# A change to a kernel

A Trainium2 kernel in raw Bass. Each change is traced through the code before it is run; then its result is given, and at the end why.

## The inputs

From the reference program:

~~~python
D_MODEL = 1024
BATCH = 1
SEQ = 512
DEPTH = 1
DEC_BATCH = 1
DEC_SEQ = 32
PAST_LEN = 512
CHUNK = 64
MIX_WIDTH = D_MODEL
WIDTH_A = MIX_WIDTH // 2
WIDTH_B = MIX_WIDTH - WIDTH_A
IN_COLS = 3 * WIDTH_A + 2 * WIDTH_B
CONV_A = 3
CONV_B = 31
N_KEYS = 128
N_EXPERTS = N_KEYS * N_KEYS
PEER_HEADS = 8
PEER_TOPK = 16
D_KEY = 128
PEER_BLOCK = 128
EPS = 1e-6
kernel_name = 'hymba_style_conv_hybrid_peer_stream_step'
_drawn_inputs = setup_inputs
def setup_inputs(seed: int = 0) -> dict:
    key = jax.random.key(seed)
    ks = jax.random.split(key, 20)
    f32 = jnp.float32
    def nrm(k, shape, scale):
        return jax.random.normal(k, shape, f32) * scale
    def gain(k, shape):
        return 1.0 + 0.05 * jax.random.normal(k, shape, f32)
    return {
        'x_prompt': nrm(ks[0], (BATCH, SEQ, D_MODEL), 1.0),
        'x_sample': nrm(ks[1], (DEC_BATCH, DEC_SEQ, D_MODEL), 1.0),
        'cache_conv_a': nrm(ks[2], (DEPTH, DEC_BATCH, CONV_A - 1, WIDTH_A), 1.0),
        'cache_conv_b': nrm(ks[3], (DEPTH, DEC_BATCH, CONV_B - 1, WIDTH_B), 1.0),
        'norm_mix_g': gain(ks[4], (DEPTH, D_MODEL)),
        'w_in': nrm(ks[5], (DEPTH, D_MODEL, IN_COLS), D_MODEL ** -0.5),
        'conv_a_w': nrm(ks[6], (DEPTH, CONV_A, WIDTH_A), CONV_A ** -0.5),
        'conv_b_w': nrm(ks[7], (DEPTH, CONV_B, WIDTH_B), CONV_B ** -0.5),
        'conv_b_b': nrm(ks[8], (DEPTH, WIDTH_B), 0.02),
        'conv_norm_g': gain(ks[9], (DEPTH, WIDTH_B)),
        'conv_norm_b': nrm(ks[10], (DEPTH, WIDTH_B), 0.02),
        'out_norm_a_g': gain(ks[11], (DEPTH, WIDTH_A)),
        'out_norm_b_g': gain(ks[12], (DEPTH, WIDTH_B)),
        'w_out': nrm(ks[13], (DEPTH, MIX_WIDTH, D_MODEL), MIX_WIDTH ** -0.5),
        'norm_ffn_g': gain(ks[14], (DEPTH, D_MODEL)),
        'w_q': nrm(ks[15], (DEPTH, D_MODEL, PEER_HEADS * 2 * D_KEY), D_MODEL ** -0.5),
        'sub_keys': nrm(ks[16], (DEPTH, PEER_HEADS, 2, N_KEYS, D_KEY), D_KEY ** -0.5),
        'u_experts': nrm(ks[17], (DEPTH, N_EXPERTS, D_MODEL), D_MODEL ** -0.5),
        'v_experts': nrm(ks[18], (DEPTH, N_EXPERTS, D_MODEL), PEER_HEADS ** -0.5),
        'final_norm_g': gain(ks[19], (D_MODEL,)),
    }
def setup_inputs(seed=0):
    import zlib
    import numpy as np
    out = dict(_drawn_inputs(seed))
    spreads = {}
    factors = {'conv_norm_b': 3.316}
    for name, (base, spread) in spreads.items():
        noise = np.random.default_rng([zlib.crc32(name.encode()), seed]).standard_normal(out[name].shape)
        drawn = base * np.exp(spread * noise) if base else spread * noise
        out[name] = __import__('jax').numpy.asarray(drawn.astype(out[name].dtype))
    for name, factor in factors.items():
        out[name] = (out[name] * factor).astype(out[name].dtype)
    return out
~~~

## The kernel

This version passes the check below. Parts that the changes do not touch are left out, as marked.

~~~python
from contextlib import ExitStack
import concourse.bass as bass
from concourse import mybir
F32 = mybir.dt.float32
F32R = mybir.dt.float32r
U32 = mybir.dt.uint32
I32 = mybir.dt.int32
F16 = mybir.dt.float16
ALU = mybir.AluOpType
ACT = mybir.ActivationFunctionType
AX_X = mybir.AxisListType.X
P = 128
D = 1024
KC = D // P
T_PROMPT, T_SAMPLE = 512, 32
T = T_PROMPT + T_SAMPLE
HALF = T // 2
WIDTH = 512
WC = WIDTH // P
TAPS_A, TAPS_B = 3, 31
HIST_A, HIST_B = TAPS_A - 1, TAPS_B - 1
PAD_A = 2 * HIST_A + T
PAD_B = 2 * HIST_B + T
HEADS, TOPK, NKEYS = 8, 16, 128
TILES = T // P
EPS = 1e-6
HALF_D = D // 2
SQ_X = KC
SQ_H = SQ_X + 3 * WC
# ... lines 30 to 32 left out
RING = 4
N_IN, N_OUT, N_Q = 5 * WC, KC, 2 * HEADS
# ... lines 35 to 40 left out
GATE_PIECES = 3
OUTPUTS = 2 * KC
FIRST_OUT = N_IN
FIRST_Q = FIRST_OUT + N_OUT
# ... lines 45 to 52 left out
PACKED = GATHERED - P
PACKED_AT = T - PACKED
PARTS = P // PACKED
PACKED_HEADS = HEADS // PARTS
GT = 32
GTS = DENSE // GT
BATCH = 4
BATCHES = GT // BATCH
U_BEFORE = 17
U_AFTER = N_U // RING - U_BEFORE - GTS
LOW_LAP = FIRST_V // RING
WHOLE = HEADS * TOPK
SLOTS = WHOLE + PACKED_HEADS * TOPK
GATE_ROWS = TILES * HEADS + PACKED_HEADS
# ... lines 67 to 69 left out
DOTS_DENSE = (0, 8) + 6 * (11,)
DOTS_PACKED = 8
DOTS_A_GROUP = 5
DOTS_EARLY = sum(DOTS_FIRST) + sum(DOTS_DENSE) + DOTS_PACKED
DOTS_BEFORE = DOTS_EARLY + GTS * DOTS_A_GROUP
# ... lines 75 to 81 stand in the diff
def sums_until(v):
    return SLOTS * (min(max(v + 1, FIRST_SUM), LAST_SUM) - FIRST_SUM) // (LAST_SUM - FIRST_SUM)
FIRST_FETCH = FIRST_Q + 7
DOTS_AT = ((0, 0), (6, 0), (9, 4), (14, 14), (24, 22), (72, 88), (78, DOTS_EARLY),
           (N_Q + RING * U_BEFORE, DOTS_EARLY), (N_Q + RING * (U_BEFORE + GTS), DOTS_BEFORE), (N_Q + N_U - 2, SLOTS),
           (N_Q + N_U + RING, SLOTS))
def fetched_by(u):
    if u < FIRST_FETCH:
        return 0
    n = u - FIRST_Q - 3
# ... lines 92 to 104 left out
def build(nc, stream, x_t, params, sub_keys, u_rows, v_rows, final_g, y_dense, y_rows, caches):
    gates_dram = nc.dram_tensor("gates_dram", (GTS, P, NKEYS, GT), F32, kind="Internal").ap()
    acts_dram = nc.dram_tensor("acts_dram", (N_U // QUARTER, P, QUARTER * DENSE), F32, kind="Internal").ap()
    with ExitStack() as ctx:
        def sb_in(stack, name, shape, dt=F32):
            return stack.enter_context(nc.sbuf_tensor(name, shape, dt))
        def sb(name, shape, dt=F32):
            return sb_in(ctx, name, shape, dt)
        def sem(name):
            return ctx.enter_context(nc.semaphore(name))
        par = sb("par", [P, N_PARAMS])
        hid = sb("hid", [P, KC, T])
        moving = ExitStack()
        mov_hi = sb_in(moving, "mov_hi", [P, KC, T], F32R)
        mov_lo = sb_in(moving, "mov_lo", [P, KC, T], F32R)
# ... lines 120 to 129 left out
        w_hi = sb("w_hi", [P, RING, KC * P], F32R)
# ... lines 131 to 143 left out
        std = sb("std", [P, T])
# ... lines 145 to 147 left out
        proj = sb_in(mixer, "proj", [P, N_IN, T])
# ... lines 149 to 151 left out
        nrm = sb_in(mixer, "nrm", [P, KC, T])
        sq = sb_in(mixer, "sq", [P, KC, T])
# ... lines 154 to 159 left out
        gate = sb("gate", [P, GATE_ROWS, TOPK])
# ... lines 161 to 213 left out
        ps_misc = ctx.enter_context(nc.psum_tensor("ps_misc", [P, 4, 512], F32))
# ... lines 215 to 221 left out
        unit_done = sem("unit_done")
        act_took = sem("act_took")
        dve_took = sem("dve_took")
# ... lines 225 to 227 left out
        sq_made = sem("sq_made")
        out_half_done = sem("out_half_done")
        late_out_done = sem("late_out_done")
        hid_made = sem("hid_made")
        sum_done = sem("sum_done")
        std_made = sem("std_made")
        sq_added = sem("sq_added")
        a_added = sem("a_added")
        taps_added = sem("taps_added")
        silu_added = sem("silu_added")
        rstd_made = sem("rstd_made")
        nrm_made = sem("nrm_made")
        mov_hi_made = sem("mov_hi_made")
        mov_lo_made = sem("mov_lo_made")
# ... lines 242 to 244 left out
        pool_step = sem("pool_step")
# ... lines 246 to 252 left out
        centred = sem("centred")
        scaled_b = sem("scaled_b")
# ... lines 255 to 259 left out
        shifted = sem("shifted")
        exp_made = sem("exp_made")
# ... lines 262 to 301 left out
        def par_col(name, i, n=1):
            return par[:, PARAMS[name] + i:PARAMS[name] + i + n]
        def halves(ap):
            return ap.rearrange("p (a b) -> p a b", a=2)
        def half(ap, a):
            return ap[:, a * HALF:(a + 1) * HALF]
# ... lines 308 to 326 left out
        def unit_psum(j):
            return ps_unit[:, 2 * (j % 2):2 * (j % 2) + 2, 0:HALF]
        def sum_psum(pair_of_banks):
            return ps_misc[:, 2 * pair_of_banks:2 * pair_of_banks + 2, 0:HALF]
        def tap_product(c, k):
            at = (k + TAPS_A * (c % 2)) * PAD_A
            return nrm[:].rearrange("p k t -> p (k t)")[:, at:at + HIST_A + T]
# ... lines 334 to 340 stand in the diff
                if not (isinstance(lap, int) and lap == 0):
                    wait_split(sp, lap - 1, j, by_dve)
                src = stream[bass.ds(RING * lap + j, 1)].rearrange("a p n -> p (a n)")
                sp.dma_start(raw[:, j, :], src).then_inc(raw_in[j], 16)
# ... lines 345 to 349 left out
            def load_gates(group, s, piece):
                part = slice(piece * GTS // GATE_PIECES, (piece + 1) * GTS // GATE_PIECES)
                g = gates_dram[part, :, bass.ds(GROUP * group, GROUP), :].rearrange("g p e t -> p g (e t)")
                sp.dma_start(gates_in[s][:, part].rearrange("p g e t -> p g (e t)"), g).then_inc(gates_back[s], 16)
            def load_x(k):
                sp.dma_start(hid[:, k], x_t[:, k]).then_inc(x_in[k], 16)
# ... lines 356 to 379 left out
            sp.wait_ge(act_took, N_IN + N_Q + N_U)
# ... lines 381 to 415 left out
        def _(pool):
# ... lines 417 to 423 left out
            def split_low(lap, j):
                pool.wait_ge(raw_in[j], 16 * (lap + 1))
                pool.wait_ge(hi_made, RING * lap + j + 1)
                if not (isinstance(lap, int) and lap == 0):
                    pool.wait_ge(unit_done, RING * (lap - 1) + j + 1)
                nc.gpsimd.tensor_tensor(w_lo[:, j, :], raw[:, j, :], w_hi[:, j, :].bitcast(F32),
                                        ALU.subtract).then_inc(lo_made, 1)
            steps = [0]
            def step(ins):
                ins.then_inc(pool_step, 1)
                steps[0] += 1
                pool.wait_ge(pool_step, steps[0])
# ... lines 436 to 442 left out
            for u in range(N_IN):
                if u == 0:
                    split_low(0, 2)
                    split_low(0, 3)
                    pool.wait_ge(rstd_made, 1)
# ... lines 448 to 452 left out
                if u in (5, 7, 9):
# ... lines 454 to 459 left out
                    times(pad_b[:, n, 2 * HIST_B + T_PROMPT:PAD_B], proj[:, 2 * n, T_PROMPT:T],
                          proj[:, 2 * n + 1, T_PROMPT:T]).then_inc(pad_b_made, 1)
                c, part = (u - 2 * WC) // 3, (u - 2 * WC) % 3
                pool.wait_ge(act_took, u + 1)
                if u < 2:
                    continue
                if u < 2 * WC:
                    times(proj[:, u], proj[:, u], rstd[:]).then_inc(in_scaled, 1)
# ... lines 468 to 503 left out
            for u in range(N_IN + 1, FIRST_U):
# ... lines 505 to 507 left out
                if u == FIRST_Q + 2:
                    for a in range(2):
                        if a == 1:
                            split_low(u // RING, u % RING)
                        for k in range(1, KC, 2):
                            pool.wait_ge(mov_hi_made, (2 + a) * KC + k + 1)
                            pool.wait_ge(nrm_made, a * KC + k + 1)
                            nc.gpsimd.tensor_tensor(half(mov_lo[:, k], a), half(nrm[:, k], a),
                                                    half(mov_hi[:, k], a).bitcast(F32),
                                                    ALU.subtract).then_inc(low_odd_made, 1)
                else:
                    split_low(u // RING, u % RING)
                if u == FIRST_OUT + RING:
                    for c in range(1, WC):
                        pool.wait_ge(sq_made, SQ_X + 2 * WC + c + 1)
                        ins = plus(sq[:, 0], sq[:, 0], sq[:, c])
                        if c < WC - 1:
                            step(ins)
                    ins.then_inc(silu_added, 1)
            for u in range(FIRST_U, RING * LOW_LAP):
                split_low(u // RING, u % RING)
                while fetched < fetched_by(u):
                    fetch(fetched)
                    fetched += 1
            for n in range(fetched, 2 * SLOTS):
# ... lines 533 to 545 stand in the diff
                            last = nc.tensor.matmul(out[:, a, :], w[:, j, k * P:(k + 1) * P],
                                                    m[:, k, a * HALF:(a + 1) * HALF],
                                                    start=(k == 0 and n == 0), stop=(k == KC - 1 and n == 2))
                last.then_inc(unit_done, 1)
            def keep_busy(out, times):
                for n in range(times):
                    nc.tensor.matmul(out, ones[:], ones[:], start=True, stop=True)
            def channel_sum(src, ks, chunks, to, n_sq=None):
                for k in ks:
                    if n_sq is not None:
                        pe.wait_ge(sq_made, n_sq + k + 1)
                    for a in range(2):
                        last = nc.tensor.matmul(sum_psum(to)[:, a, :], ones[:], src(k)[:, a * HALF:(a + 1) * HALF],
                                                start=(k == 0), stop=(k == chunks - 1))
                    if k == chunks - 1:
                        last.then_inc(sum_done, 1)
            def total(squares, n, last_made, to, halves_of=(0, 1)):
                for src, last_one in ((squares[:, 0], False), (squares[:, KC - 1], True)):
                    if last_one:
                        pe.wait_ge(*last_made)
                    else:
                        pe.wait_ge(sq_added, n)
                    for a in halves_of:
                        last = nc.tensor.matmul(sum_psum(to)[:, a, :], ones[:], half(src, a),
                                                start=not last_one, stop=last_one)
                last.then_inc(sum_done, 1)
            def first_units():
                def passes(j, w, m, k, first=False, last=False):
                    for a in range(2):
                        ins = nc.tensor.matmul(unit_psum(j)[:, a, :], w[:, j, k * P:(k + 1) * P], half(m[:, k], a),
# ... lines 576 to 578 left out
                for k in range(KC):
                    pe.wait_ge(mov_hi_made, k + 1)
# ... lines 581 to 585 left out
                    pe.wait_ge(mov_lo_made, k + 1)
                    passes(0, w_hi, mov_lo, k)
                passes(0, w_lo, mov_hi, KC - 1, last=True).then_inc(unit_done, 1)
# ... lines 589 to 593 left out
                for k in range(KC):
# ... lines 595 to 598 left out
                    ins = passes(1, w_lo, mov_hi, k, last=(k == KC - 1))
                ins.then_inc(unit_done, 1)
            def square_sum(src, made, n, last_one):
                pe.wait_ge(made, n)
                for a in range(2):
                    ins = nc.tensor.matmul(sum_psum(0)[:, a, :], ones[:], half(src, a), start=not last_one, stop=last_one)
                if last_one:
                    ins.then_inc(sum_done, 1)
            pe.wait_ge(consts_made, 2)
            for n in range(WARM_UP):
                nc.tensor.matmul(unit_psum(0)[:, 0, 0:P], ones[:], ones[:], start=True, stop=True)
            first_units()
            for j in range(2, RING):
                pe.wait_ge(act_took, j - 1)
                unit(0, j, mov_hi, mov_lo)
            with pe.Fori(1, N_IN // RING - 1) as lap:
                for j in range(RING):
                    pe.wait_ge(act_took, RING * lap + j - 1)
                    unit(lap, j, mov_hi, mov_lo)
# ... lines 618 to 626 stand in the diff
                u = FIRST_OUT + group * WC + n
                pe.wait_ge(hi_made, u + 1)
                pe.wait_ge(lo_made, u + 1)
                for o in range(2):
                    q = KC * group + 2 * n + o
                    if q in (2, 3):
                        pe.wait_ge(std_made, 5 - q)
                    elif q > 3:
                        pe.wait_ge(dve_took, q - 3 if q < 6 else q - 1)
                    out = out_psum(q)
                    for k in range(WC):
                        if ready and o == 0:
                            pe.wait_ge(mov_hi_made, ready + k + 1)
                            pe.wait_ge(mov_lo_made, ready + k + 1)
                        for m, (w, mov) in enumerate(((w_hi, mov_hi), (w_hi, mov_lo), (w_lo, mov_hi))):
                            for a in range(2):
                                at = (WC * o + k) * P
                                last = nc.tensor.matmul(out[:, a, :], w[:, j, at:at + P],
                                                        mov[:, WC * group + k, a * HALF:(a + 1) * HALF],
                                                        start=(k == 0 and m == 0), stop=(k == WC - 1 and m == 2))
                    last.then_inc(unit_done if o else out_half_done, 1)
            def first_out(o, w, mov, k, first=False, last=False):
                at = (WC * o + k) * P
                for a in range(2):
# ... lines 651 to 673 stand in the diff
            pe.wait_ge(dve_took, WC)
            pe.wait_ge(silu_added, 1)
            channel_sum(lambda c: sq[:, c], (0,), 1, 1)
            for n in range(WC - 1):
                out_unit(1, n)
            pe.wait_ge(hi_made, FIRST_Q)
            pe.wait_ge(lo_made, FIRST_Q)
            for a in range(2):
                for o in range(2):
# ... lines 683 to 703 stand in the diff
                            if j == 0:
                                pe.wait_ge(mov_hi_made, (2 + a) * KC + k + 1)
                                if k % 2:
                                    pe.wait_ge(low_odd_made, (a * KC + k) // 2 + 1)
                                else:
                                    pe.wait_ge(mov_lo_made, 2 * KC + (a * KC + k) // 2 + 1)
                            for m, (w, mov) in enumerate(((w_hi, mov_hi), (w_hi, mov_lo), (w_lo, mov_hi))):
                                last = nc.tensor.matmul(unit_psum(j)[:, a, :], w[:, j, kj * P:(kj + 1) * P],
                                                        half(mov[:, kj], a),
                                                        start=(kj == 0 and m == 0), stop=(kj == KC - 1 and m == 2))
                            if a == 1 and kj == KC - 1:
                                last.then_inc(unit_done, 1)
            def head_scores(head, s):
                pe.wait_ge(act_took, N_IN + 2 * head + 2)
                if not (isinstance(head, int) and head == 0):
                    pe.wait_ge(scores_took, head)
                for side in range(2):
# ... lines 721 to 724 left out
                    part, at = (head % PARTS) * PACKED, (head // PARTS) * 2 * NKEYS + side * NKEYS
# ... lines 726 to 732 left out
            pe.wait_ge(nrm_made, 2 * KC)
# ... lines 734 to 740 left out
            def q_unit(n):
# ... lines 742 to 744 left out
                for a in range(2):
                    if n == 2:
                        pe.wait_ge(act_took, N_IN + 1)
                    elif a == 0:
                        pe.wait_ge(q_half_took, n - 2)
                    else:
                        pe.wait_ge(act_took, N_IN + n)
# ... lines 752 to 756 left out
                    last.then_inc(unit_done if a else q_half_done, 1)
# ... lines 758 to 770 left out
            def u_unit(lap, j):
                pe.wait_ge(act_took, N_IN + N_Q + RING * lap + j - 1)
# ... lines 773 to 779 left out
                last.then_inc(unit_done, 1)
# ... lines 781 to 836 left out
            def value_unit(lap, j, opening=False):
                pe.wait_ge(hi_made, FIRST_V + RING * lap + j + 1)
                pe.wait_ge(prod_lo_made, RING * lap + j + 1)
                for t in range(DTILES):
                    if opening and t == DTILES - 1:
                        pe.wait_ge(act_took, N_IN + N_Q + N_U)
# ... lines 843 to 851 left out
                last.then_inc(unit_done, 1)
# ... lines 853 to 868 left out
        def _(act):
            def split_high(lap, j):
                lap, j = lap + j // RING, j % RING
                act.wait_ge(raw_in[j], 16 * (lap + 1))
                if not (isinstance(lap, int) and lap == 0):
                    act.wait_ge(unit_done, RING * (lap - 1) + j + 1)
                nc.scalar.activation(w_hi[:, j, :], raw[:, j, :], ACT.Copy).then_inc(hi_made, 1)
            def take(lap, j, out, func=ACT.Copy):
                act.wait_ge(unit_done, RING * lap + j + 1)
                nc.scalar.activation(halves(out), unit_psum(j % RING), func).then_inc(act_took, 1)
            def root(n, to, scale, out=std):
                act.wait_ge(sum_done, n)
                nc.scalar.activation(halves(out[:]), sum_psum(to), ACT.Sqrt, bias=eps[:], scale=scale).then_inc(std_made, 1)
# ... lines 882 to 885 left out
            for k in range(KC):
# ... lines 887 to 889 left out
                nc.scalar.activation(mov_hi[:, k], hid[:, k], ACT.Copy,
                                     scale=par_col("mix_g", k)).then_inc(mov_hi_made, 1)
            nc.scalar.activation(sum_psum(1), halves(hid[:, 0]), ACT.Square).then_inc(sq_made, 1)
            split_high(0, 1)
            for k in range(1, KC):
                nc.scalar.activation(sq[:, k], hid[:, k], ACT.Square).then_inc(sq_made, 1)
# ... lines 896 to 899 left out
            def gates_of(c):
                act.wait_ge(in_scaled, 2 * c + 1)
                nc.scalar.activation(proj[:, 2 * c + 1], proj[:, 2 * c + 1], ACT.Sigmoid).then_inc(sigmoid_made, 1)
            def taps_of(c):
                act.wait_ge(pad_a_made, c + 1)
                for k in range(TAPS_A):
                    last = nc.scalar.activation(tap_product(c, k), pad_a[:, c, k:k + HIST_A + T], ACT.Copy,
                                                scale=par_col("conv_a_w", c * TAPS_A + k))
                last.then_inc(taps_made, 1)
            def squares_a(c):
                act.wait_ge(ya_made, c + 1)
                nc.scalar.activation(sq[:, WC + c], proj[:, 2 * WC + 3 * c], ACT.Square).then_inc(sq_made, 1)
            def group_high(c, src, gain):
                nc.scalar.activation(mov_hi[:, c], src, ACT.Copy, scale=gain).then_inc(mov_hi_made, 1)
            for u in range(N_IN):
# ... lines 915 to 926 stand in the diff
                    gates_of(0)
                if 4 <= u <= 2 * WC and u % 2 == 0:
                    gates_of(u // 2 - 1)
                if u == 2 * WC:
                    nc.scalar.activation(first_copy[:], eps[:], ACT.Sqrt)
                if u > 2 * WC and part == 1 and c > 0:
# ... lines 933 to 941 stand in the diff
            root(4, 0, 1.0 / WIDTH, out=std_a)
            split_high(first_out, 2)
            split_high(first_out, 3)
            act.wait_ge(cache_made, 1)
            act.dma_start(caches, cache_out[:]).then_inc(cache_saved, 16)
            for c in range(WC):
                act.wait_ge(scaled_b, c + 1)
                nc.scalar.activation(proj[:, 2 * c + 1], proj[:, 2 * c], ACT.Silu, bias=par_col("conv_norm_b", c),
                                     scale=par_col("conv_norm_g", c)).then_inc(silu_made, 1)
            split_high(first_out + 1, 0)
            for c in range(WC):
                act.wait_ge(silu_made, c + 1)
                nc.scalar.activation(sq[:, c], proj[:, 2 * c + 1], ACT.Square).then_inc(sq_made, 1)
            for c in range(WC):
                group_high(WC + c, proj[:, 2 * c + 1], par_col("out_b_g", c))
            split_high(first_out + 1, 1)
            act.wait_ge(rstd_made, 3)
            root(5, 1, 1.0 / WIDTH)
            split_high(first_out + 1, 2)
            split_high(first_out + 1, 3)
            for n in range(KC):
                if n in (2, 4):
                    split_high(FIRST_Q // RING, n // 2 - 1)
# ... lines 965 to 985 stand in the diff
                                     ACT.Copy).then_inc(scores_g_took, 1)
                for bank, t0, t1 in ((0, 0, 2), (1, 2, DTILES)):
                    last = nc.scalar.activation(
                        scores[:, head, t0:t1, :].rearrange("p t n -> p (t n)"),
                        ps_misc[:, bank, 0:2 * NKEYS * (t1 - t0)], ACT.Copy)
                last.then_inc(scores_took, 1)
            def q_unit(n):
                if n:
                    split_high(FIRST_Q // RING, n + 2)
                if n < 2:
                    take(FIRST_Q // RING, n, q_ring[:, n])
                    return
                act.wait_ge(q_half_done, n - 1)
                nc.scalar.activation(q_ring[:, n % RING, 0:HALF], ps_unit[:, 0, 0:HALF], ACT.Copy).then_inc(q_half_took, 1)
                act.wait_ge(unit_done, FIRST_Q + n + 1)
                nc.scalar.activation(q_ring[:, n % RING, HALF:T], ps_unit[:, 1, 0:HALF], ACT.Copy).then_inc(act_took, 1)
            tokens = nrm[:, :, PACKED_AT:T].unsqueeze(2).broadcast_to([P, KC, PARTS, PACKED])
            nc.scalar.activation(x_copies[:], tokens, ACT.Copy).then_inc(packed_copied, 1)
            act.wait_ge(mov_lo_made, 3 * KC)
            act.wait_ge(low_odd_made, KC)
            act.dma_start(keys[:], sub_keys).then_inc(keys_in, 16)
            for n in range(N_Q):
                q_unit(n)
                if n == 1:
                    act.wait_ge(act_took, N_IN + 2)
# ... lines 1011 to 1016 left out
            def spill(lap, pair):
                act.wait_ge(act_took, N_IN + N_Q + RING * lap + 2 * pair + 2)
# ... lines 1019 to 1021 left out
            def u_unit(lap, j, first=False, between=None):
# ... lines 1023 to 1027 left out
                act.wait_ge(unit_done, FIRST_U + RING * lap + j + 1)
                nc.scalar.activation(act_ring[:, j], dense_psum(j), ACT.Gelu).then_inc(act_took, 1)
                if j % 2:
                    spill(lap, j // 2)
            for u in range(RING):
                u_unit(0, u, first=True)
                if u == 0:
                    take_scores(HEADS - 1)
                    nc.scalar.activation(scores_x[:].rearrange("p h n -> p (h n)"), ps_misc[:, 2, :],
                                         ACT.Copy).then_inc(scores_g_took, 1)
# ... lines 1038 to 1045 stand in the diff
                act.wait_ge(g_done, BATCHES * tg + b + 1)
                nc.scalar.activation(gates[:, s, :, BATCH * b:BATCH * (b + 1)].rearrange("p i t -> p t i"),
                                     ps_misc[:, b % 2, :].rearrange("p (t i) -> p t i", t=BATCH),
                                     ACT.Copy, scale=1.0 / GATE_UP).then_inc(g_took, 1)
            def gate_group(tg):
                s = tg % 2
                for j in range(RING):
                    def between():
# ... lines 1054 to 1062 left out
            def product_high(v):
                act.wait_ge(prod_made, v + 1)
                if v >= RING:
                    act.wait_ge(unit_done, FIRST_V + v - RING + 1)
# ... lines 1067 to 1081 left out
            act.wait_ge(unit_done, FIRST_V)
# ... lines 1083 to 1117 left out
        def _(dve):
            count = {"n": 0, "loop": 0}
            def step(ins):
                ins.then_inc(dve_step, 1)
                count["n"] += 1
            def settle():
                dve.wait_ge(dve_step, count["n"] + count["loop"])
# ... lines 1125 to 1128 left out
            def mov_low(n0, k, src, gain):
                dve.wait_ge(mov_hi_made, n0 + 1)
                nc.vector.scalar_tensor_tensor(out=mov_lo[:, k], in0=src, scalar=gain, in1=mov_hi[:, k].bitcast(F32),
                                               op0=ALU.mult, op1=ALU.subtract).then_inc(mov_lo_made, 1)
            def add_square(squares, k, n_sq=None):
                if n_sq:
                    dve.wait_ge(sq_made, n_sq)
                settle()
                ins = nc.vector.tensor_tensor(squares[:, 0], squares[:, 0], squares[:, k], ALU.add)
                if k == KC - 2:
                    ins.then_inc(sq_added, 1)
                else:
                    step(ins)
            def reciprocal(n, out, src=std):
                dve.wait_ge(std_made, n)
                nc.vector.reciprocal(out, src[:]).then_inc(rstd_made, 1)
# ... lines 1145 to 1152 left out
            for k in range(KC):
                dve.wait_ge(x_in[k * XQ // KC], 16)
                mov_low(k, k, hid[:, k], par_col("mix_g", k))
                if k == 0:
                    dve.wait_ge(raw_in[0], 16)
                    dve.wait_ge(hi_made, 1)
                    nc.vector.tensor_tensor(w_lo[:, 0, :], raw[:, 0, :], w_hi[:, 0, :].bitcast(F32),
                                            ALU.subtract).then_inc(lo_made, 1)
            for k in range(1, KC - 1):
                dve.wait_ge(sq_made, k + 1)
                settle()
                out = sum_psum(1) if k < KC - 2 else halves(sq[:, 0])
                ins = nc.vector.tensor_tensor(out, sum_psum(1), halves(sq[:, k]), ALU.add)
                if k < KC - 2:
                    step(ins)
            ins.then_inc(sq_added, 1)
# ... lines 1169 to 1193 left out
            for c in range(WC):
                if c == 0:
                    dve.wait_ge(act_took, 2)
                    dve.wait_ge(rstd_made, 1)
                    nc.vector.tensor_tensor(proj[:, 1], proj[:, 1], rstd[:], ALU.mult).then_inc(in_scaled, 1)
                    step(nc.vector.tensor_tensor(proj[:, 0], proj[:, 0], rstd[:], ALU.mult))
                    settle()
                    dve.wait_ge(sigmoid_made, 1)
                    nc.vector.tensor_tensor(pad_b[:, c, 2 * HIST_B + T_PROMPT:PAD_B], proj[:, 0, T_PROMPT:T],
                                            proj[:, 1, T_PROMPT:T], ALU.mult)
                    nc.vector.tensor_tensor(pad_b[:, c, HIST_B:HIST_B + T_PROMPT], proj[:, 0, 0:T_PROMPT],
                                            proj[:, 1, 0:T_PROMPT], ALU.mult).then_inc(first_pad_made, 1)
                    dve.wait_ge(first_pad_made, 1)
                else:
# ... lines 1208 to 1224 stand in the diff
            settle()
            dve.wait_ge(pad_a_made, WC)
            nc.vector.tensor_tensor(h[:, T_PROMPT:T], taps[0][:, HIST_A + T_PROMPT:], taps[2][:, HIST_A + T_PROMPT:],
# ... lines 1228 to 1237 stand in the diff
                if q % 2:
                    dve.wait_ge(unit_done, n + 1)
                else:
                    dve.wait_ge(out_half_done, q // 2 + 1)
                k = q % KC
                step(nc.vector.tensor_tensor(out_psum(q), out_psum(q), halves(factor), ALU.mult))
                settle()
                dve.wait_ge(dve_took, q)
                nc.vector.tensor_tensor(halves(hid[:, k]), halves(hid[:, k]), out_psum(q), ALU.add).then_inc(dve_took, 1)
            reciprocal(3, rstd_a, std_a)
# ... lines 1248 to 1256 stand in the diff
                nc.vector.tensor_copy(out[:, :, 0, :], pad[:, :, T_PROMPT:T_PROMPT + hist])
                last = nc.vector.tensor_copy(out[:, :, 1, :], pad[:, :, 2 * hist + T - hist:2 * hist + T])
            last.then_inc(cache_made, 1)
            for q in range(2, KC - 2):
                add_output(q, rstd_a)
            for c in range(WC):
                mov_low(KC + WC + c, WC + c, proj[:, 2 * c + 1], par_col("out_b_g", c))
            for q in range(KC - 2, KC):
                add_output(q, rstd_a)
            reciprocal(4, rstd_b)
            dve.wait_ge(rstd_made, 4)
            settle()
            for q in range(KC, OUTPUTS - 2):
                add_output(q, rstd_b)
                if q > KC + 1:
# ... lines 1272 to 1312 stand in the diff
            dve.wait_ge(ident_made, 2)
            nc.vector.tensor_copy(ident_half[:], ident[:])
            nc.vector.tensor_copy(twice_iota[:], iota_i[:].unsqueeze(2).broadcast_to([P, P, 2]))
            LOWEST = -3.0e38
# ... lines 1317 to 1327 left out
            def add_row(m):
                n, s = SLOTS + m, value_slot(m)
                total = sums if s < WHOLE else sums_x
                dve.wait_ge(row_in[n % ROWS_RING], 16 * (n // ROWS_RING + 1))
                dve.wait_ge(row_used, n)
                nc.vector.scalar_tensor_tensor(out=total[:], in0=rows[:, n % ROWS_RING, :], scalar=weight[:, s:s + 1],
                                               in1=total[:], op0=ALU.mult, op1=ALU.add).then_inc(row_used, 1)
# ... lines 1335 to 1404 left out
            def soften():
                nc.vector.tensor_tensor(gate[:], tops[:], tops[:, :, 0:1].broadcast_to([P, GATE_ROWS, TOPK]),
                                        ALU.subtract).then_inc(shifted, 1)
                dve.wait_ge(exp_made, 1)
# ... lines 1409 to 1412 left out
                nc.vector.tensor_tensor(gate[:], gate[:], gate_sum[:].unsqueeze(2).broadcast_to([P, GATE_ROWS, TOPK]),
                                        ALU.mult).then_inc(gate_made, 1)
# ... lines 1415 to 1461 left out
            def hot_batch(n):
# ... lines 1463 to 1466 left out
                def by_token(m):
                    at = by_slot(m, BATCH * n, BATCH * (n + 1)).rearrange("p (g x) -> p g x", x=2)
# ... lines 1469 to 1574 left out
            for h in range(2):
                part = slice(h * HALF_D, (h + 1) * HALF_D)
                scale_rows(t, y_sb[:, t, part], value_banks(t)[:, h, :], part)
def kernel(x_prompt, x_sample, cache_conv_a, cache_conv_b, norm_mix_g, w_in, conv_a_w, conv_b_w, conv_b_b,
# ... lines 1579 to 1610 left out
    ins = [nc.dram_tensor(name, a.shape, mybir.dt.from_np(a.dtype), kind="ExternalInput").ap()
# ... lines 1612 to 1623 left out
~~~

## The check

Each version is built for the chip and then run in the instruction-level simulator with its race detector on. The run must end, and the outputs must be finite and agree with the reference within bounds. A version can fail by a data race, a semaphore race, a deadlock, NaN or inf, wrong values, a read of memory that it has not written, or a refusal by the build. The simulator fills memory that was never written with NaN and refuses most reads of bytes that still belong to an earlier tile. The race detector takes semaphore waits and drains, with what follows from them, as order. Queue order serves between TensorE's matmuls and transposes, except in the row-tile case below; on another engine it does not order a compute instruction's write after an earlier compute instruction's read, whatever the distance. It also counts as data races, when nothing orders them, two engines on one PSUM bank and 32-partition quadrant, reads included; two matmuls from different row tiles of one tiling mode into one bank and quadrant; and two Pool instructions in which different Q7 cores both read or both write the same 16 partitions, the cores being counted from each operand's start partition. A wait on an engine's compute instruction covers its earlier compute instructions. Most reads of SBUF or PSUM bytes last written under another tensor's name are refused, padding included.

## Change 1, to the kernel above

~~~diff
--- before.py
+++ after.py
@@ -75,7 +75,7 @@
 FIRST_SUM, LAST_SUM = 3, N_V - 8
 AHEAD = 3
 MADE_AHEAD = AHEAD + 1
-BUSY_FFN = 12
+BUSY_FFN = 10
 WARM_UP = 12
 def value_slot(m):
     return (m + WHOLE) % SLOTS
@@ -334,7 +334,7 @@
         tap_sums = [ps_misc[:, 2 * n:2 * n + 2, :].rearrange("p b n -> p (b n)")[:, 0:HIST_B + T] for n in range(2)]
         def out_psum(q):
             return sum_psum(q - 2) if q in (2, 3) else unit_psum(q)
-        std_a, rstd_c = proj[:, N_IN - 2], proj[:, N_IN - 5]
+        std_a, rstd_c, std_c = proj[:, N_IN - 2], proj[:, N_IN - 5], proj[:, N_IN - 8]
         @block.sync
         def _(sp):
             def load(lap, j, by_dve=False):
@@ -533,13 +533,13 @@
                 fetch(n)
         @block.tensor
         def _(pe):
-            def unit(lap, j, hi, lo, between=None):
+            def unit(lap, j, hi, lo, between=None, at=0):
                 u = RING * lap + j
                 pe.wait_ge(hi_made, u + 1)
                 pe.wait_ge(lo_made, u + 1)
                 out = unit_psum(j)
                 for k in range(KC):
-                    if between and k == 2:
+                    if between and k == at:
                         between()
                     for n, (w, m) in enumerate(((w_hi, hi), (w_hi, lo), (w_lo, hi))):
                         for a in range(2):
@@ -618,9 +618,11 @@
             def sum_conv():
                 pe.wait_ge(conv_b_made, WC)
                 channel_sum(lambda c: proj[:, 2 * c], range(WC), WC, 0)
+            def sum_centred():
+                channel_sum(lambda c: sq[:, c], range(WC), WC, 1, SQ_X + WC - 2)
             for j in range(RING):
                 pe.wait_ge(act_took, N_IN - RING + j - 1)
-                unit(N_IN // RING - 1, j, mov_hi, mov_lo, sum_conv if j == RING - 1 else None)
+                unit(N_IN // RING - 1, j, mov_hi, mov_lo, (None, None, sum_conv, sum_centred)[j], (0, 0, 4, 3)[j])
             def out_unit(group, n):
                 j = n % RING
                 ready = KC + group * WC if n == 0 else None
@@ -651,23 +653,29 @@
                     ins = nc.tensor.matmul(out_psum(o)[:, a, :], w[:, 0, at:at + P], half(mov[:, k], a),
                                            start=first, stop=last)
                 return ins
-            channel_sum(lambda c: sq[:, c], range(WC), WC, 1, SQ_X + WC - 1)
-            pe.wait_ge(act_took, N_IN)
+            def first_low(k):
+                pe.wait_ge(mov_lo_made, KC + k + 1)
+                for o in range(2):
+                    ins = first_out(o, w_hi, mov_lo, k, last=(k == WC - 1))
+                    if k == WC - 1:
+                        ins.then_inc(unit_done if o else out_half_done, 1)
             pe.wait_ge(hi_made, FIRST_OUT + 1)
             pe.wait_ge(lo_made, FIRST_OUT + 1)
             for k in range(WC):
                 pe.wait_ge(mov_hi_made, KC + k + 1)
                 for o in range(2):
+                    if k == 0:
+                        pe.wait_ge(act_took, N_IN - 1 + o)
                     first_out(o, w_hi, mov_hi, k, first=(k == 0))
                     first_out(o, w_lo, mov_hi, k)
+                if k == WC - 2:
+                    first_low(0)
+                    first_low(1)
             pe.wait_ge(a_added, 1)
             pe.wait_ge(sq_made, SQ_X + 2 * WC)
             channel_sum(lambda n: sq[:, (WC, KC - 1)[n]], range(2), 2, 0)
-            for o in range(2):
-                for k in range(WC):
-                    pe.wait_ge(mov_lo_made, KC + k + 1)
-                    ins = first_out(o, w_hi, mov_lo, k, last=(k == WC - 1))
-                ins.then_inc(unit_done if o else out_half_done, 1)
+            first_low(2)
+            first_low(3)
             out_unit(0, 1)
             out_unit(0, 2)
             out_unit(0, 3)
@@ -683,21 +691,25 @@
                     if a == 0:
                         pe.wait_ge(dve_took, OUTPUTS - 3 + o)
                     for k in range(WC):
+                        if a and o and k == 2:
+                            total(sq, 2, (sq_made, SQ_H + KC), 0, (0,))
                         for m, (w, mov) in enumerate(((w_hi, mov_hi), (w_hi, mov_lo), (w_lo, mov_hi))):
                             at = (WC * o + k) * P
                             last = nc.tensor.matmul(unit_psum(o)[:, a, :], w[:, RING - 1, at:at + P],
                                                     half(mov[:, WC + k], a),
                                                     start=(k == 0 and m == 0), stop=(k == WC - 1 and m == 2))
                     last.then_inc(unit_done if a and o else late_out_done, 1)
-            total(sq, 2, (sq_made, SQ_H + KC), 0, (0,))
-            total(sq, 3, (sq_made, SQ_H + KC + 2), 0, (1,))
-            pe.wait_ge(dve_took, OUTPUTS)
+            pe.wait_ge(dve_took, OUTPUTS - 1)
             def first_queries():
                 for j in range(2):
                     pe.wait_ge(hi_made, FIRST_Q + j + 1)
                     pe.wait_ge(lo_made, FIRST_Q + j + 1)
                 for a, lag in ((0, 0), (1, 3)):
+                    if a == 1:
+                        pe.wait_ge(dve_took, OUTPUTS)
                     for k in range(KC + lag):
+                        if a == 0 and k == 3:
+                            total(sq, 3, (sq_made, SQ_H + KC + 2), 0, (1,))
                         for j, kj in ((0, k), (1, k - lag)):
                             if not 0 <= kj < KC:
                                 continue
@@ -915,12 +927,17 @@
                 c, part = (u - 2 * WC) // 3, (u - 2 * WC) % 3
                 if 0 < u < N_IN - 1:
                     split_high(0, u + 3)
+                if u == N_IN - 1:
+                    root(3, 1, 1.0 / WIDTH, out=std_c)
                 if u > 2 * WC and part == 2:
                     taps_of(c)
-                if u == N_IN - 1:
+                if u == N_IN - 2:
                     for n in range(WC):
                         act.wait_ge(centred, n + 1)
                         nc.scalar.activation(sq[:, n], proj[:, 2 * n], ACT.Square).then_inc(sq_made, 1)
+                if u == N_IN - 1:
+                    act.wait_ge(unit_done, N_IN)
+                    group_high(0, proj[:, 2 * WC], par_col("out_a_g", 0))
                 if u > 0:
                     take(0, u, proj[:, u])
                 if u == 1:
@@ -933,9 +950,8 @@
                     squares_a(c - 1)
             first_out = FIRST_OUT // RING
             act.wait_ge(act_took, N_IN)
-            for c in range(WC - 1):
+            for c in range(1, WC - 1):
                 group_high(c, proj[:, 2 * WC + 3 * c], par_col("out_a_g", c))
-            root(3, 1, 1.0 / WIDTH)
             act.wait_ge(ya_made, WC)
             group_high(WC - 1, proj[:, 2 * WC + 3 * (WC - 1)], par_col("out_a_g", WC - 1))
             squares_a(WC - 1)
@@ -965,21 +981,28 @@
                 if n < KC - 2:
                     act.wait_ge(dve_took, KC + n + 1)
                     nc.scalar.activation(sq[:, n], hid[:, n], ACT.Square).then_inc(sq_made, 1)
-            for a in range(2):
-                for n in (KC - 2, KC - 1):
-                    act.wait_ge(hid_made, n - (KC - 2) + 2 * a + 1)
-                    nc.scalar.activation(half(sq[:, n], a), half(hid[:, n], a), ACT.Square).then_inc(sq_made, 1)
-            act.wait_ge(rstd_made, 4)
-            for a in range(2):
+            def last_square(n, a):
+                act.wait_ge(hid_made, n - (KC - 2) + 2 * a + 1)
+                nc.scalar.activation(half(sq[:, n], a), half(hid[:, n], a), ACT.Square).then_inc(sq_made, 1)
+            def root_half(a):
                 act.wait_ge(sum_done, 6 + a)
                 nc.scalar.activation(half(std[:], a), sum_psum(0)[:, a, :], ACT.Sqrt, bias=eps[:],
                                      scale=1.0 / D).then_inc(std_made, 1)
+            act.wait_ge(rstd_made, 4)
+            last_square(KC - 2, 0)
+            last_square(KC - 1, 0)
+            last_square(KC - 2, 1)
+            root_half(0)
             for a in range(2):
                 if a == 1:
                     split_high(FIRST_Q // RING, 2)
                 for k in range(KC):
                     act.wait_ge(nrm_made, a * KC + k + 1)
                     nc.scalar.activation(half(mov_hi[:, k], a), half(nrm[:, k], a), ACT.Copy).then_inc(mov_hi_made, 1)
+                    if a == 0 and k == 1:
+                        last_square(KC - 1, 1)
+                    if a == 0 and k == 4:
+                        root_half(1)
             def take_scores(head):
                 act.wait_ge(scores_done, head + 1)
                 nc.scalar.activation(scores_g[head // 4][:, head % 4], ps_misc[:, 1, 2 * NKEYS:4 * NKEYS],
@@ -1038,8 +1061,9 @@
             for lap in range(1, U_BEFORE - 1):
                 for j in range(RING):
                     u_unit(lap, j)
-            act.wait_ge(shifted, 1)
-            nc.scalar.activation(gate[:], gate[:], ACT.Exp).then_inc(exp_made, 1)
+                    if lap == U_BEFORE - 2 and j == 1:
+                        act.wait_ge(shifted, 1)
+                        nc.scalar.activation(gate[:], gate[:], ACT.Exp).then_inc(exp_made, 1)
             for j in range(RING):
                 u_unit(U_BEFORE - 1, j)
             def take_gates(tg, s, b):
@@ -1208,17 +1232,17 @@
                     dve.wait_ge(pad_b_made, c)
                     dve.wait_ge(conv_b_made, c)
                 conv_b(c)
-            for c in range(1, WC - 1):
-                dve.wait_ge(sq_made, SQ_X + c + 1)
-                ins = nc.vector.tensor_tensor(sq[:, WC], sq[:, WC], sq[:, WC + c], ALU.add)
-                if c < WC - 2:
-                    step(ins)
-                    settle()
-            ins.then_inc(a_added, 1)
+            def add_square_a(c, n_sq):
+                dve.wait_ge(sq_made, n_sq)
+                return nc.vector.tensor_tensor(sq[:, WC], sq[:, WC], sq[:, WC + c], ALU.add)
+            step(add_square_a(1, SQ_X + 2))
             dve.wait_ge(sum_done, 2)
             for c in range(WC):
                 nc.vector.scalar_tensor_tensor(out=halves(proj[:, 2 * c]), in0=sum_psum(0), scalar=-1.0 / WIDTH,
                                                in1=halves(proj[:, 2 * c]), op0=ALU.mult, op1=ALU.add).then_inc(centred, 1)
+            settle()
+            add_square_a(2, SQ_X + WC + 3).then_inc(a_added, 1)
+            reciprocal(2, rstd_c, std_c)
             dve.wait_ge(taps_made, WC)
             taps, h = [tap_product(WC - 1, k) for k in range(TAPS_A)], proj[:, 2 * WC + 3 * (WC - 1)]
             step(nc.vector.tensor_tensor(taps[0], taps[0], taps[1], ALU.add))
@@ -1228,10 +1252,19 @@
                                     ALU.add)
             nc.vector.tensor_tensor(h[:, 0:T_PROMPT], taps[0][:, 0:T_PROMPT], taps[2][:, 0:T_PROMPT],
                                     ALU.add).then_inc(taps_added, 1)
-            for c in range(WC - 1):
+            def scale_b(c):
+                if c == 0:
+                    dve.wait_ge(rstd_made, 2)
+                    dve.wait_ge(centred, WC)
+                nc.vector.tensor_tensor(proj[:, 2 * c], proj[:, 2 * c], rstd_c, ALU.mult).then_inc(scaled_b, 1)
+            scale_b(0)
+            for c in range(2):
                 mov_low(KC + c, c, proj[:, 2 * WC + 3 * c], par_col("out_a_g", c))
-            reciprocal(2, rstd_c)
-            mov_low(KC + WC - 1, WC - 1, proj[:, 2 * WC + 3 * (WC - 1)], par_col("out_a_g", WC - 1))
+            scale_b(1)
+            for c in range(2, WC):
+                mov_low(KC + c, c, proj[:, 2 * WC + 3 * c], par_col("out_a_g", c))
+            scale_b(2)
+            scale_b(3)
             rstd_a, rstd_b, part = proj[:, 2 * WC + 1], proj[:, 2 * WC + 2], (proj[:, 2 * WC + 4], proj[:, 2 * WC + 5])
             def add_output(q, factor):
                 n = FIRST_OUT + q // 2
@@ -1248,9 +1281,6 @@
             dve.wait_ge(rstd_made, 3)
             for q in range(2):
                 add_output(q, rstd_a)
-            dve.wait_ge(centred, WC)
-            for c in range(WC):
-                nc.vector.tensor_tensor(proj[:, 2 * c], proj[:, 2 * c], rstd_c, ALU.mult).then_inc(scaled_b, 1)
             dve.wait_ge(pad_a_made, WC)
             for pad, hist, at in ((pad_a, HIST_A, 0), (pad_b, HIST_B, CACHE_A)):
                 out = cache_out[:, at:at + WC * 2 * hist].rearrange("p (c s n) -> p c s n", c=WC, s=2)
@@ -1272,41 +1302,62 @@
                     add_square(sq, q - KC - 1, SQ_H + q - KC)
             add_square(sq, KC - 3, SQ_H + KC - 2)
             settle()
-            for a in range(2):
-                for o in range(2):
-                    k = KC - 2 + o
-                    if a and o:
-                        dve.wait_ge(unit_done, FIRST_Q)
-                    else:
-                        dve.wait_ge(late_out_done, 2 * a + o + 1)
-                    ins = nc.vector.tensor_tensor(half(part[o], a), unit_psum(o)[:, a, :], half(rstd_b, a), ALU.mult)
-                    if a:
-                        ins.then_inc(dve_took, 1)
-                        dve.wait_ge(dve_took, OUTPUTS - 1 + o)
-                    else:
-                        step(ins)
-                        settle()
-                    nc.vector.tensor_tensor(half(hid[:, k], a), half(hid[:, k], a), half(part[o], a),
-                                            ALU.add).then_inc(hid_made, 1)
+            def last_output(a, o):
+                k = KC - 2 + o
+                if a and o:
+                    dve.wait_ge(unit_done, FIRST_Q)
+                else:
+                    dve.wait_ge(late_out_done, 2 * a + o + 1)
+                ins = nc.vector.tensor_tensor(half(part[o], a), unit_psum(o)[:, a, :], half(rstd_b, a), ALU.mult)
+                if a:
+                    ins.then_inc(dve_took, 1)
+                    dve.wait_ge(dve_took, OUTPUTS - 1 + o)
+                else:
+                    step(ins)
+                    settle()
+                nc.vector.tensor_tensor(half(hid[:, k], a), half(hid[:, k], a), half(part[o], a),
+                                        ALU.add).then_inc(hid_made, 1)
+            def last_add(a):
                 dve.wait_ge(sq_made, SQ_H + KC - 1 + 2 * a)
                 nc.vector.tensor_tensor(half(sq[:, 0], a), half(sq[:, 0], a), half(sq[:, KC - 2], a),
                                         ALU.add).then_inc(sq_added, 1)
-            dve.wait_ge(hid_made, 4)
+            def rstd_half(a):
+                dve.wait_ge(std_made, 5 + a)
+                nc.vector.reciprocal(ps_misc[:, 2 + a, 0:HALF], half(std[:], a)).then_inc(rstd_made, 1)
+                dve.wait_ge(rstd_made, 5 + a)
+            def norm(k, a):
+                if a == 1 or k >= KC - 2:
+                    dve.wait_ge(hid_made, 4 if a else 2)
+                nc.vector.scalar_tensor_tensor(out=half(nrm[:, k], a), in0=half(hid[:, k], a),
+                                               scalar=par_col("ffn_g", k), in1=ps_misc[:, 2 + a, 0:HALF],
+                                               op0=ALU.mult, op1=ALU.mult).then_inc(nrm_made, 1)
+            def norm_low(k, a):
+                dve.wait_ge(mov_hi_made, (2 + a) * KC + k + 1)
+                dve.wait_ge(nrm_made, a * KC + k + 1)
+                nc.vector.tensor_tensor(half(mov_lo[:, k], a), half(nrm[:, k], a),
+                                        half(mov_hi[:, k], a).bitcast(F32), ALU.subtract).then_inc(mov_lo_made, 1)
+            last_output(0, 0)
+            last_output(0, 1)
+            last_add(0)
+            last_output(1, 0)
+            rstd_half(0)
+            norm(0, 0)
+            norm(1, 0)
+            norm_low(0, 0)
+            last_output(1, 1)
+            last_add(1)
             for a in range(2):
-                dve.wait_ge(std_made, 5 + a)
-                rstd_f = ps_misc[:, 2 + a, 0:HALF]
-                nc.vector.reciprocal(rstd_f, half(std[:], a)).then_inc(rstd_made, 1)
-                dve.wait_ge(rstd_made, 5 + a)
-                for k in range(KC):
-                    nc.vector.scalar_tensor_tensor(out=half(nrm[:, k], a), in0=half(hid[:, k], a),
-                                                   scalar=par_col("ffn_g", k), in1=rstd_f,
-                                                   op0=ALU.mult, op1=ALU.mult).then_inc(nrm_made, 1)
-                    if k % 2:
-                        dve.wait_ge(mov_hi_made, (2 + a) * KC + k)
-                        dve.wait_ge(nrm_made, a * KC + k)
-                        nc.vector.tensor_tensor(half(mov_lo[:, k - 1], a), half(nrm[:, k - 1], a),
-                                                half(mov_hi[:, k - 1], a).bitcast(F32),
-                                                ALU.subtract).then_inc(mov_lo_made, 1)
+                if a == 1:
+                    rstd_half(1)
+                    norm(0, 1)
+                    norm(1, 1)
+                for k in range(2, KC):
+                    norm(k, a)
+                    if a == 1 and k == 2:
+                        norm_low(0, 1)
+                    if k in (4, 6):
+                        norm_low(k - 2, a)
+                norm_low(KC - 2, a)
             dve.wait_ge(iota_made, 1)
             dve.wait_ge(mov_lo_made, 3 * KC)
             dve.wait_ge(low_odd_made, KC)
~~~

### Trace

1. Hunks in order.
- `BUSY_FFN` 12 to 10 (dummy matmul count).
- `std_c = proj[:, N_IN - 8]`, row 12.
- `unit` gains `at`; `sum_conv` moves to unit 18 (k 4), new `sum_centred` to unit 19 (k 3), banks 2-3 of `ps_misc`.
- First output unit: low passes 0,1 come before the A sum, 2,3 after; `act_took` waits per output.
- Late output and queries: both `total` calls move inside loops; the `dve_took` wait is split 15/16.
- ACT: `root(3)`, centred squares and `group_high(0)` earlier; last squares and half roots interleaved with the `mov_hi` copies; Exp moved to lap 15, j 1.
- DVE: A squares split around centring, `scale_b` earlier, final norm restructured.

2. `sq_made` numbering. ACT makes 8 x-squares, then `squares_a(0)` at u=12 gives 9 and `squares_a(1)` at u=15 gives 10. At u=18 the centred block precedes `take`, so it gives 11-14. `squares_a(2)`, after that take, gives 15, and `squares_a(3)` gives 16. `sum_centred` waits 10+k+1 = 11..14. `add_square_a(1, SQ_X + 2)` waits 10 and `add_square_a(2, SQ_X + WC + 3)` waits 15. PE waits `SQ_X + 2 * WC` = 16. All match.

3. Is there a cycle at u=18? ACT, before taking 18, waits `centred` 4. DVE needs `sq_made` 10 and `sum_done` 2. PE gives that sum inside unit 18, whose own wait is `act_took` 17 (u=16 taken). It also waits `conv_b_made` 4, whose convolutions need proj rows 0-7, taken long before. Unit 19 waits `act_took` 18 and then `sq_made` 11-14, which ACT posts before it waits for unit 18. ACT at u=19 waits `sum_done` 3 from the middle of unit 19. No edge returns.

4. Banks. `sum_psum(1)` is banks 2-3, also covered by `tap_sums[1]`. PE has already waited `conv_b_made` WC in unit 18, so all four convolutions are behind it. DVE reads banks 0-1 for centring while PE writes 2-3. The later A sum into 0-1 waits `a_added`, a DVE instruction after the centring reads. `out_psum(3)` waits `std_made` 2 (root 3) and `out_psum(2)` waits 3 (root 4): the order is unchanged.

5. Does `std_c` trample live data? Row 12 is part 1 of c=1. ACT executed `taps_of(1)` at u=13 behind `pad_a_made` 2 and `squares_a(1)` at u=15 behind `ya_made` 2, so that channel's product chain is finished. Its consumers' lines are left out; the printed order supports a free row. `part[0]` is the same row 12, but DVE writes it only after `rstd_made` 2, which covers the reciprocal's read. `rstd_c`, row 15, is written after `sq_made` 15, hence after ya of channel 2.

6. `scale_b` waits `rstd_made` 2 and `centred` 4. ACT's reads of rows 2c for the squares precede the `sq_made` 15 that DVE awaited; PE's reads precede `sum_done` 2. `scaled_b` still rises c=0..3 for Silu. The old wait on `centred` WC travels with it.

7. `group_high(0)` overwrites `mov_hi` row 0 while unit 19 reads it? `act.wait_ge(unit_done, N_IN)` stands directly before. DVE's `mov_low(8, 0)` waits `mov_hi_made` 9, so `mov_lo` row 0 inherits that order. Counts 9..12 follow c=0..3.

8. First output unit: o=0 writes `unit_psum(0)`, last filled by unit 18, and waits `act_took` 19. o=1 writes `unit_psum(1)`, filled by unit 19, and waits 20. Start sits on k=0 and stop on `first_low(3)`. The A sum between them uses other banks, so its `first_mm` clears none of these bits (the Trainium skill's PSUM page gives one bank per clear on trn2). `first_low(0)` and `(1)` need DVE `mov_low`, which needs no later PE result. `first_low(2)` and `(3)` need ACT's groups and DVE.

9. The second half. `sq_made`: six hidden squares give 21-26, then (6,0)=27, (7,0)=28, (6,1)=29, (7,1)=30. `last_add` waits 27 and 29; `total` waits 28 and 30 with `sq_added` 2 and 3. `hid_made` is posted (0,0),(0,1),(1,0),(1,1), and `last_square` asks 1,2,3,4. All agree.

10. Cycle test. PE at a=1,o=1,k=2 needs `last_add(0)`, which needs late outputs 1,2 and squares (6,0); square (7,0) needs `hid_made` 2. All come from a=0. `last_output(1, 0)` needs `late_out_done` 3, already issued. ACT (6,1), then `root_half(0)`, needs `sum_done` 6. DVE then does norms 0,1 and `norm_low(0, 0)`, needing `mov_hi_made` 17. ACT gives 17 and 18 before waiting `hid_made` 4. DVE's `last_output(1, 1)` waits the end of PE's late unit, which has no further wait. Closed.

11. Second total: in `first_queries` at k=3, after k=0..2, PE needs `mov_lo_made` 17, 18 and one odd low row. Count 18 is `norm_low(2, 0)`, after `norm(4, 0)`, needing `mov_hi_made` 19. ACT reaches 21 before `root_half(1)` waits `sum_done` 7. `norm_low(4, 0)` needs 21, available. `norm_low(6, 0)` needs 23, after `root_half(1)`, for which PE already has what it needs. The order of DVE lows (0,2,4,6 per half) gives 17..24, matching PE's formula (a=1,k=0: 21).

12. Overwrites made possible by the early `sum_done` 6: ACT writes `mov_hi` half 0, rows 0 and 1, while PE finishes a=1, which reads half 1. The a=0 reads precede the total, and half-1 writes await `nrm_made` 9, after `unit_done` 28. `mov_lo` follows alike. Query a=0 writes ps_unit banks 0 and 2, whose readers lie before `dve_took` 15; bank 3, read by `last_output(1, 1)`, is written only after `dve_took` 16.

13. DVE self-hazards: `norm(0, 0)` without a hid wait reads row 0, whose add is covered by `dve_took` 15. Rows 6,7 wait `hid_made` 2, and half 1 waits 4. `rstd_half` waits its own reciprocal. The norm has one PSUM tensor input, as VectorE permits. DVE uses banks 2-3 of `ps_misc`; PE totals and ACT roots use 0-1.

14. Left out: the call of `first_queries` and the target of the BUSY_FFN dummies. Were the call behind `pe.wait_ge(nrm_made, 2 * KC)`, half-1 norms would wait for a total inside it. Its per-row waits on `mov_hi_made` and `mov_lo_made` suit a call before that line; undecided by print.

15. Exp: ACT now waits `shifted` two units sooner. Could DVE's work before `soften` need Pool fetches gated by `split_low` of units ACT has not split? `DOTS_AT` puts DOTS_EARLY at 78, close to unit 61's index of 74; the split lead and the fetch lead are left out. Nothing printed forms the cycle.

16. Forecast: every renumbered count matches and no printed cycle or shared bank appears. The riskiest new access is ACT's early `mov_hi` half-0 write beside the late output unit, closed by the halves being disjoint and by `sum_done` 6. The residual risk is a hang at the two places whose lines are left out.

Verdict before the run: it passes the check (chance of passing: 75 in 100).

### Result

The version passed the check.

## Why change 1 passed

A near version failed with a data race:

~~~text
RaceCondition: Single-core race (core 0)
WRITE(std) without proper synchronization with prior op READ(std) which is Pool instruction #68, but this WRITE is only synchronized with Pool instructions through #66.
Prior Instruction I-965 :  PL TensorTensor wait:S[act_took]>=19 out=[dt.float32@proj_set+9248:[[10880, 128], [1, 544]]] in=[dt.float32@proj_set+9248:[[10880, 128], [1, 544]], dt.float32@std_set:[[544, 128], [1, 544]]] op=AluOpType.mult  update:S[pool_step]++1
[cut]
~~~

From that version to this one:

~~~diff
--- before.py
+++ after.py
@@ -335,5 +335,5 @@
         def out_psum(q):
             return sum_psum(q - 2) if q in (2, 3) else unit_psum(q)
-        std_a, rstd_c = proj[:, N_IN - 2], proj[:, N_IN - 5]
+        std_a, rstd_c, std_c = proj[:, N_IN - 2], proj[:, N_IN - 5], proj[:, N_IN - 8]
         @block.sync
         def _(sp):
@@ -929,5 +929,5 @@
                     split_high(0, u + 3)
                 if u == N_IN - 1:
-                    root(3, 1, 1.0 / WIDTH)
+                    root(3, 1, 1.0 / WIDTH, out=std_c)
                 if u > 2 * WC and part == 2:
                     taps_of(c)
@@ -1243,5 +1243,5 @@
             settle()
             add_square_a(2, SQ_X + WC + 3).then_inc(a_added, 1)
-            reciprocal(2, rstd_c)
+            reciprocal(2, rstd_c, std_c)
             dve.wait_ge(taps_made, WC)
             taps, h = [tap_product(WC - 1, k) for k in range(TAPS_A)], proj[:, 2 * WC + 3 * (WC - 1)]
~~~

The riskiest part of the change is taking `root(3, ...)` at `u == N_IN - 1`, ahead of `taps_of(3)`. At that point Pool may still be scaling channel 3.

The near version wrote that root into the default `std`. Its message names the unprotected read: a Pool `TensorTensor` on `proj_set+9248`, which is row 9248 / 544 = 17 (c = 3, part 0), with `std_set` as the second operand. The write was ordered only through Pool #66, and the read is #68. The cut message does not print the write, but the only write to `std` that the differing lines take away is `root(3)`.

The decisive line is `std_c = proj[:, N_IN - 8]`, used by `root(3, ..., out=std_c)` and `reciprocal(2, rstd_c, std_c)`. Row 12 is channel 1, part 1. Before the new write ACT ran `squares_a(1)`, which waited `ya_made` 2 at u = 15; the lines that read row 12 are left out, and the pass bears out that none of them is still open.

In the kernel before the change, `root(3)` came after the loop and so after `taps_of(3)`, whose `act.wait_ge(pad_a_made, c + 1)` asks for 4. That wait likely covered the Pool read; the Pool lines are left out.

The deciding rule comes from the check and the message: a write needs a path of semaphore waits or drains from every earlier read on another engine.

On a chip. No chip run of this version is shown, and a pass in the simulator leaves that open.

The trace in hindsight. The forecast was right. Step 5 decided it by arguing from the printed order that row 12 is free, but it never asked what `std` itself still served, so the hazard the near version shows was not named. Steps 2, 3 and 8 to 12 recount correctly: `act_took` 17 to 20, `sq_made` 11 to 16 and 27 to 30, `mov_lo_made` 17 to 24. Steps 5, 14 and 15 rested partly on left-out lines. The pass settles the two hang doubts, the call of `first_queries` and the earlier Exp, for the simulator only.

To carry over. When a write into a shared scratch buffer moves earlier on one engine, list the other engines' last reads of that buffer and the waits the write used to stand behind. If the write now precedes those waits, its new destination needs its own proof of being free.
